# A change to a kernel

A Trainium2 kernel in Tile for eight cores. Each change is traced through the code before it is run; then its result is given, and at the end why.

## The inputs

From the reference program:

~~~python
D_MODEL = 1024
BATCH = 1
SEQ = 1024
DEPTH = 1
ATT_HEADS = 8
ATT_QK_DIM = 64
ATT_V_DIM = 2 * ATT_QK_DIM
ATT_QK_WIDTH = ATT_HEADS * 2 * ATT_QK_DIM
ATT_WIDTH = ATT_HEADS * ATT_V_DIM
Q_BLOCK = 128
REL_BUCKETS = 32
REL_MAX_DIST = 128
SSM_INNER = 2 * D_MODEL
SSM_HEAD_DIM = 64
SSM_HEADS = SSM_INNER // SSM_HEAD_DIM
SSM_GROUPS = 8
SSM_HEADS_PER_GROUP = SSM_HEADS // SSM_GROUPS
SSM_STATE = 128
SSM_CONV = 4
SSM_CHUNK = 256
SSM_CONV_DIM = SSM_INNER + 2 * SSM_GROUPS * SSM_STATE
N_BRANCH = 2
EPS = 1e-6
SPLITS = (ATT_QK_WIDTH, ATT_QK_WIDTH, ATT_WIDTH, ATT_WIDTH,
          SSM_INNER, SSM_CONV_DIM, SSM_HEADS, N_BRANCH * D_MODEL)
D_IN_PROJ = sum(SPLITS)
SPLIT_IDX = [int(v) for v in np.cumsum(SPLITS)[:-1]]
kernel_name = "hybrid_diffattn_mamba2_gated_parallel"
~~~

The reference program's inputs, by name, type and shape, before any split over the cores:

~~~text
x: bfloat16 [1, 1024, 1024]
g_pre: bfloat16 [1, 1024]
w_in: bfloat16 [1, 1024, 12320]
att_lambda_q1: bfloat16 [1, 64]
att_lambda_k1: bfloat16 [1, 64]
att_lambda_q2: bfloat16 [1, 64]
att_lambda_k2: bfloat16 [1, 64]
att_subln_g: bfloat16 [1, 128]
rel_bias: bfloat16 [32, 8]
conv_w: bfloat16 [1, 4, 4096]
conv_b: bfloat16 [1, 4096]
dt_bias: bfloat16 [1, 32]
a_log: bfloat16 [1, 32]
d_skip: bfloat16 [1, 32]
ssm_norm_g: bfloat16 [1, 2048]
w_att_proj: bfloat16 [1, 1024, 1024]
w_ssm_proj: bfloat16 [1, 2048, 1024]
w_out: bfloat16 [1, 1024, 1024]
g_post: bfloat16 [1, 1024]
~~~

## The kernel

This version passes the check below.

~~~python
import math
import ml_dtypes
import numpy as np
import concourse.bass as bass
from concourse import mybir
from concourse.libnrt import PhysicalAddress, logical_to_physical_core_id
from concourse.replica_groups import get_dma_mask_from_physical
BF = mybir.dt.bfloat16
F32 = mybir.dt.float32
AF = mybir.ActivationFunctionType
OP = mybir.AluOpType
AX = mybir.AxisListType
GROUPS = [list(range(8))]
EPS = 1e-6
NEG = -1e30
P = 128
LAMBDA_INIT = 0.8 - 0.6 * math.exp(-0.3 * 0)
OFF_Q, OFF_K, OFF_V, OFF_G = 0, 1024, 2048, 3072
OFF_Z, OFF_XS, OFF_B, OFF_C = 4096, 6144, 8192, 9216
OFF_DT, OFF_M = 10240, 10272
def input_shard_spec():
    return {}
def _bucket(n):
    nf = np.maximum(n, 1).astype(np.float32)
    large = 16 + (np.log(nf / np.float32(16)) / np.float32(math.log(8.0)) * np.float32(16)).astype(np.int32)
    large = np.minimum(large, 31)
    return np.where(n < 16, n, large)
def _constants():
    i = np.arange(P)
    ident = np.eye(P)
    flip = np.eye(P)[::-1]
    cbm = np.where(i[None, :] >= i[:, None], 0.25, 0.0)
    neg = np.where(i[None, :] >= i[:, None], 0.0, NEG)
    ones = np.ones((P, P))
    sel = np.zeros((P, 32))
    for r in range(96):
        sel[r, r % 32] = 1.0
    packed = np.concatenate([ident, flip, cbm, neg, ones, sel], axis=1)
    tri = np.where(i[None, :] >= i[:, None], 1.0, 0.0)
    packed32 = np.concatenate([tri, np.ones((P, P))], axis=1)
    m = np.arange(384)
    dist = 255 - m
    oh = np.zeros((33, 384))
    ok = dist >= 0
    b = _bucket(np.maximum(dist, 0))
    oh[b[ok], m[ok]] = 1.0
    oh[31, ok] -= 1.0
    oh[32, ~ok] = NEG
    return (
        packed.astype(np.float32).astype(ml_dtypes.bfloat16),
        packed32.astype(np.float32),
        oh.astype(np.float32).astype(ml_dtypes.bfloat16),
    )
def _routes(arm):
    me = arm.logical % 8
    base = arm.logical - me
    res = []
    for r in range(8):
        phys = logical_to_physical_core_id(base + r, arm.node_id_4)
        res.append((PhysicalAddress.from_phys(phys), get_dma_mask_from_physical(int(arm) % 128, phys)))
    return me, res
def _gather0(tc, every, mine, stream=None):
    with tc.collective(replica_groups=GROUPS, shared_outs=[every], sems=7, stream=stream) as cc:
        for arm in tc.SwitchCoreId([mybir.EngineType.Pool], n=128):
            me, routes = _routes(arm)
            if me:
                pa, mask = routes[0]
                cc.remote_dma_fused([bass.RemoteDMATransfer(
                    dma_engine_mask=mask,
                    src=mine,
                    dst=bass.Dst(every[:, me, :], rid=pa.rid, pnc=pa.pnc, write_sem=cc.sems[me - 1].sem),
                )])
            else:
                cc.wait_entry_barrier(synchronizes=[every])
                for r in range(1, 8):
                    cc.wait_inc(cc.sems[r - 1], bin(routes[r][1]).count("1"), acquire=[every[:, r, :]])
def kernel(tc, ins, outs):
    nc = tc.nc
    ins = {k: v[:] for k, v in ins.items()}
    pid = nc.partition_id()
    V, S, G, T = nc.vector, nc.scalar, nc.gpsimd, nc.tensor
    cbf_np, cf_np, oh_np = _constants()
    cbf_d = nc.inline_tensor(cbf_np, name="cbf")
    cf_d = nc.inline_tensor(cf_np, name="cf")
    oh_d = nc.inline_tensor(oh_np, name="oh")
    gvec_d = nc.dram_tensor("gvec", [1, 384], BF)
    x = ins["x"][0]
    w_in = ins["w_in"][0]
    out = outs[0][0]
    with (
        tc.sbuf_pool(name="cst", bufs=1) as cst,
        tc.sbuf_pool(name="wk", bufs=2) as wk,
        tc.psum_pool(name="ps", bufs=2) as ps,
        tc.psum_pool(name="ps1", bufs=1) as ps1,
        tc.psum_pool(name="ps4", bufs=4) as ps4,
    ):
        def mm(name="mm"):
            return ps.tile([P, 512], F32, name=name, tag="mm")
        def sm(shape, dt=F32, name="sm"):
            return ps1.tile(shape, dt, name=name, tag="sm")
        def tp(shape, dt=BF, name="tp"):
            return ps1.tile(shape, dt, name=name, tag="tp")
        with tc.block(schedule_with_timeline_sim=True):
            order = tc.manual_schedule(engines={mybir.EngineType.SP, mybir.EngineType.Pool})
            order.__enter__()
            SP, POOL = mybir.EngineType.SP, mybir.EngineType.Pool
            wr = w_in.rearrange("(k p) n -> p k n", p=P)
            def wslice(off, width):
                return wr[:, :, off:off + 8 * width][:, :, bass.ds(pid * width, width)]
            def crow(ap, off, width):
                return ap[:, off:off + 8 * width][:, bass.ds(pid * width, width)]
            x_sb = cst.tile([P, 8, 1024], BF, name="x_sb", tag="x16")
            gpr = cst.tile([8, P], BF, name="gpr")
            cbf = cst.tile([P, 672], BF, name="cbf")
            ident, flip = cbf[:, 0:128], cbf[:, 128:256]
            cbmask, negm = cbf[:, 256:384], cbf[:, 384:512]
            ones_bf, sel = cbf[:, 512:640], cbf[0:96, 640:672]
            cf = cst.tile([P, 256], F32, name="cf")
            tri, ones_f = cf[:, 0:128], cf[:, 128:256]
            w_big = cst.tile([P, 8, 1284], BF, name="w_big", tag="w20")
            w_q, w_k, w_vgd = w_big[:, :, 0:128], w_big[:, :, 128:256], w_big[:, :, 256:516]
            w_xbc, w_z = w_big[:, :, 516:1028], w_big[:, :, 1028:1284]
            rows = cst.tile([32, P], BF, name="rows")
            relc = cst.tile([33, 1], BF, name="relc")
            oh = cst.tile([33, 384], BF, name="oh")
            mhalf = cst.tile([P, 8], F32, name="mhalf")
            qz = cst.tile([P, 2, 1024], BF, name="qz", tag="qz4")
            lamv = cst.tile([P, 4, 64], BF, name="lamv")
            brow = cst.tile([P, 12], BF, name="brow")
            cbrow = cst.tile([P, 512], BF, name="cbrow")
            uT = cst.tile([P, 4, 1027], BF, name="uT", tag="u8")
            gsb = cst.tile([1, 384], BF, name="gsb")
            hank = cst.tile([P, 256], BF, name="hank")
            w_m = [cst.tile([P, 8, 1024], BF, name=f"w_m{j}", tag="x16" if j == 0 else "w_m1") for j in range(2)]
            w_ssm = cst.tile([P, 16, 1024], BF, name="w_ssm")
            x_own = cst.tile([64, 2, 1024], BF, name="x_own")
            xr = x.rearrange("(i p) d -> p i d", p=P)
            cw, cb_in = ins["conv_w"][0], ins["conv_b"]
            V.memset(relc[:], 1.0)
            V.memset(rows[:], 0.0)
            V.memset(qz[64:128, 0, :], 0.0)
            V.memset(qz[0:64, 1, :], 0.0)
            V.memset(cbrow[:], 0.0)
            V.memset(uT[:, :, 0:3], 0.0)
            for j in range(2):
                nc.scalar.dma_start(out=x_sb[:, j, :], in_=xr[:, j, :])
            G.memset(mhalf[:], -0.5)
            nc.gpsimd.dma_start(out=relc[0:32, :], in_=ins["rel_bias"][:, bass.ds(pid, 1)])
            nc.gpsimd.dma_start(out=rows[8:12, :], in_=crow(cw, 2048, 128))
            nc.gpsimd.dma_start(out=rows[12:16, :], in_=crow(cw, 3072, 128))
            for blk in range(2):
                nc.gpsimd.dma_start(out=rows[4 * blk:4 * blk + 4, :], in_=crow(cw, 0, 256)[:, blk * P:(blk + 1) * P])
            nc.sync.dma_start(out=ident, in_=cbf_d[:, 0:128])
            nc.sync.dma_start(out=oh[:], in_=oh_d[:])
            for j in range(2, 4):
                nc.sync.dma_start(out=x_sb[:, j, :], in_=xr[:, j, :])
            nc.sync.dma_start(out=gpr[:], in_=ins["g_pre"].rearrange("a (b c) -> (a b) c", c=P))
            nc.sync.dma_start(out=w_q, in_=wslice(OFF_Q, 128))
            nc.sync.dma_start(out=w_k, in_=wslice(OFF_K, 128))
            bank = ps1.tile([P, 512], F32, name="bank", tag="sm")
            warm = bank[:, 0:128]
            for j in range(44):
                T.matmul(warm, ident, ident, start=j == 0, stop=j == 43)
            gp_ps = tp([P, 8])
            T.transpose(gp_ps[:], gpr[:], ident[0:8, 0:8])
            gpre = cst.tile([P, 8], F32, name="gpre")
            V.tensor_copy(gpre[:], gp_ps[:])
            gps = bank[0:1, 0:384]
            T.matmul(gps, relc[:], oh[:], start=True, stop=True)
            S.copy(gsb[:], gps)
            for j in range(2):
                nc.sync.dma_start(out=x_sb[:, 4 + 2 * j:6 + 2 * j, :], in_=xr[:, 4 + 2 * j:6 + 2 * j, :])
            nc.sync.dma_start(out=gvec_d[:], in_=gsb[:])
            nc.sync.dma_start(out=w_vgd[:, :, 0:128], in_=wslice(OFF_V, 128))
            nc.sync.dma_start(out=w_vgd[:, :, 128:256], in_=wslice(OFF_G, 128))
            base = gvec_d[:]
            han_ap = bass.AP(base.tensor, base.offset, [[1, P], [1, 256]])
            nc.sync.dma_start(out=hank[:], in_=han_ap)
            nc.sync.dma_start(out=cbf[:, 128:672], in_=cbf_d[:, 128:672])
            for j, nm in enumerate(("dt_bias", "a_log", "d_skip")):
                nc.sync.dma_start(out=brow[:, 4 * j:4 * j + 4], in_=ins[nm][:, bass.ds(pid * 4, 4)].to_broadcast([P, 4]))
            nc.sync.dma_start(out=w_vgd[:, :, 256:260], in_=wslice(OFF_DT, 4))
            nc.sync.dma_start(out=w_xbc[:, :, 384:512], in_=wslice(OFF_C, 128))
            nc.sync.dma_start(out=w_xbc[:, :, 256:384], in_=wslice(OFF_B, 128))
            nc.sync.dma_start(out=w_xbc[:, :, 0:256], in_=wslice(OFF_XS, 256))
            nc.sync.dma_start(out=cbrow[0:1, 0:256], in_=crow(cb_in, 0, 256))
            nc.sync.dma_start(out=cbrow[0:1, 256:384], in_=crow(cb_in, 2048, 128))
            nc.sync.dma_start(out=cbrow[0:1, 384:512], in_=crow(cb_in, 3072, 128))
            nc.sync.dma_start(out=cf[:], in_=cf_d[:])
            nc.sync.dma_start(out=w_z, in_=wslice(OFF_Z, 256))
            for g in range(2):
                nc.sync.dma_start(out=x_own[:, g, :], in_=x[512 * g:512 * g + 512, :][bass.ds(pid * 64, 64), :])
            for j in range(2):
                nc.sync.dma_start(out=w_m[j][:], in_=wr[:, :, OFF_M + 1024 * j:OFF_M + 1024 * j + 1024])
            for j in range(2):
                nc.sync.dma_start(out=w_ssm[:, 8 * j:8 * j + 8], in_=ins["w_ssm_proj"][0].rearrange("(k p) n -> p k n", p=P)[:, 8 * j:8 * j + 8])
            xss = cst.tile([P, 8], F32, name="xss")
            xrs = cst.tile([P, 8], F32, name="xrs")
            hT = cst.tile([P, 8, 1024], BF, name="hT", tag="h16")
            kT = cst.tile([P, 1024], BF, name="kT")
            v_sb = cst.tile([P, 8, P], BF, name="v_sb")
            gs = cst.tile([P, 8, P], BF, name="gs")
            dtr = cst.tile([P, 8, 4], F32, name="dtr")
            def norm_half(h):
                tiles = [ps4.tile([P, 2, 512], BF, name="tx", tag="S") for _ in range(4)]
                for pair in range(2):
                    i0 = 4 * h + 2 * pair
                    junk = wk.tile([P, 1024], BF, name="junk", tag="p0")
                    S.activation(junk[:], x_sb[:, i0, :], AF.Square, accum_out=xss[:, i0:i0 + 1])
                    junk2 = wk.tile([P, 1024], BF, name="junk2", tag="am")
                    if h:
                        S.activation(junk2[:], x_sb[:, i0 + 1, :], AF.Square, accum_out=xss[:, i0 + 1:i0 + 2])
                    else:
                        V.tensor_tensor_reduce(junk2[:], x_sb[:, i0 + 1, :], x_sb[:, i0 + 1, :], 1.0, 0.0, OP.mult, OP.add, xss[:, i0 + 1:i0 + 2])
                    V.tensor_scalar(xrs[:, i0:i0 + 2], xss[:, i0:i0 + 2], 1.0 / 1024, EPS, OP.mult, OP.add)
                    G.tensor_tensor(xrs[:, i0:i0 + 2], xrs[:, i0:i0 + 2], mhalf[:, 0:2], OP.pow)
                    for i in (i0, i0 + 1):
                        xn = wk.tile([P, 1024], BF, name="xn", tag="p1")
                        V.tensor_scalar(xn[:], x_sb[:, i, :], xrs[:, i:i + 1], None, OP.mult)
                        c = (i % 4) * P
                        for k in range(8):
                            T.transpose(tiles[k // 2][:, k % 2, c:c + P], xn[:, k * P:(k + 1) * P], ident)
                for k in range(8):
                    dst = hT[:, k, h * 512:h * 512 + 512]
                    if k % 3 == 1:
                        S.activation(dst, tiles[k // 2][:, k % 2, :], AF.Copy, scale=gpre[:, k:k + 1])
                    else:
                        V.tensor_scalar(dst, tiles[k // 2][:, k % 2, :], gpre[:, k:k + 1], None, OP.mult)
            def qk_half(h):
                sl = slice(h * 512, h * 512 + 512)
                pq = mm()
                for k in range(8):
                    T.matmul(pq[:], w_q[:, k, :], hT[:, k, sl], start=k == 0, stop=k == 7)
                V.tensor_scalar(qz[0:64, 0, sl], pq[0:64, :], 0.125, None, OP.mult)
                S.mul(qz[64:128, 1, sl], pq[64:128, :], 0.125)
                pk = mm()
                for k in range(8):
                    T.matmul(pk[:], w_k[:, k, :], hT[:, k, sl], start=k == 0, stop=k == 7)
                S.copy(kT[:, sl], pk[:])
            def vgd(i):
                pv = mm()
                for k in range(8):
                    T.matmul(pv[:, 0:260], hT[:, k, i * P:(i + 1) * P], w_vgd[:, k, :], start=k == 0, stop=k == 7)
                S.copy(v_sb[:, i, :], pv[:, 0:128])
                th = wk.tile([P, P], BF, name="thg")
                S.activation(th[:], pv[:, 128:256], AF.Tanh, scale=0.5)
                V.scalar_tensor_tensor(gs[:, i, :], th[:], 1.0, pv[:, 128:256], OP.add, OP.mult)
                V.tensor_tensor(dtr[:, i, :], pv[:, 256:260], brow[:, 0:4], OP.add)
            hTo = cst.tile([P, 8, 2, 64], BF, name="hTo")
            sendA = cst.tile([P, 8, 3, 64], BF, name="sendA")
            sendO = cst.tile([P, 8, 64], BF, name="sendO")
            sendY = cst.tile([P, 8, 2, 64], BF, name="sendY")
            recvA = cst.tile([P, 8, 192], BF, name="recvA")
            recvO = cst.tile([P, 8, 64], BF, name="recvO")
            recvY = cst.tile([P, 8, 128], BF, name="recvY")
            def attend(i):
                n = (i + 1) * P
                pr = []
                st = wk.tile([P, 16], F32, name="st")
                for c in range(2):
                    pc = wk.tile([P, 1024], BF, name=f"p{c}", tag=f"p{c}")
                    sps = []
                    for a in range(0, n, 512):
                        e = min(n, a + 512)
                        lo = max(a, n - 256)
                        sp = ps4.tile([P, 512], F32, name="sp", tag="S")
                        T.matmul(sp[:, 0:e - a], qz[:, c, i * P:(i + 1) * P], kT[:, a:e], start=True, stop=lo >= e)
                        if lo < e:
                            T.matmul(sp[:, lo - a:e - a], flip, hank[:, 256 - n + lo:256 - n + e], start=False, stop=True)
                        j = 2 * len(sps) + c
                        V.tensor_reduce(st[:, j:j + 1], sp[:, 0:e - a], AX.X, OP.max, negate=True)
                        sps.append((sp, a, e))
                    nm = st[:, c:c + 1]
                    if len(sps) == 2:
                        nm = st[:, 4 + c:5 + c]
                        V.tensor_tensor(nm, st[:, c:c + 1], st[:, 2 + c:3 + c], OP.min)
                    for j, (sp, a, e) in enumerate(sps):
                        q = 6 + 2 * j + c
                        S.activation(pc[:, a:e], sp[:, 0:e - a], AF.Exp, bias=nm, accum_out=st[:, q:q + 1])
                    pr.append(pc)
                s0, s1 = st[:, 6:7], st[:, 7:8]
                if n > 512:
                    V.tensor_tensor(st[:, 10:12], st[:, 6:8], st[:, 8:10], OP.add)
                    s0, s1 = st[:, 10:11], st[:, 11:12]
                V.reciprocal(st[:, 12:13], s1)
                V.scalar_tensor_tensor(st[:, 12:13], st[:, 12:13], s0, nlam, OP.mult, OP.mult)
                am = wk.tile([P, 1024], BF, name="am", tag="am")
                V.scalar_tensor_tensor(am[:, 0:n], pr[1][:, 0:n], st[:, 12:13], pr[0][:, 0:n], OP.mult, OP.add)
                apx = tp([P, 8, P])
                aT = wk.tile([P, 8, P], BF, name="aT")
                for kb in range(i + 1):
                    T.transpose(apx[:, kb, :], am[:, kb * P:(kb + 1) * P], ident)
                S.copy(aT[:, 0:i + 1, :], apx[:, 0:i + 1, :])
                po = bank[:, 0:128]
                for kb in range(i + 1):
                    T.matmul(po, aT[:, kb, :], v_sb[:, kb, :], start=kb == 0, stop=kb == i)
                osq = wk.tile([P, P], BF, name="osq")
                S.activation(osq[:], po, AF.Square, scale=P ** -0.5, accum_out=st[:, 13:14])
                V.scalar_tensor_tensor(st[:, 14:15], s0, EPS, s0, OP.mult, OP.mult)
                V.tensor_tensor(st[:, 14:15], st[:, 14:15], st[:, 13:14], OP.add)
                G.tensor_tensor(st[:, 15:16], st[:, 14:15], mhalf[:, 0:1], OP.pow)
                og = wk.tile([P, P], BF, name="og")
                V.scalar_tensor_tensor(og[:], po, st[:, 15:16], gs[:, i, :], OP.mult, OP.mult)
                ot = bank[:, 128:192].bitcast(BF)
                T.transpose(ot, og[:], ident)
                od = sendA[:, 2 * i:2 * i + 2, 0, :] if i < 4 else sendO[:, 2 * i - 8:2 * i - 6, :]
                V.tensor_scalar(od, ot.rearrange("p (a b) -> p a b", a=2), sg[:], None, OP.mult)
            bc = cst.tile([P, 2, 1024], BF, name="bc")
            BT, CT = bc[:, 0, :], bc[:, 1, :]
            btk = cst.tile([P, 8, P], BF, name="btk")
            def xbc_half(h):
                sl = slice(h * 512, h * 512 + 512)
                for blk in (3, 2, 0, 1):
                    pu = mm()
                    for k in range(8):
                        T.matmul(pu[:], w_xbc[:, k, blk * P:(blk + 1) * P], hT[:, k, sl], start=k == 0, stop=k == 7)
                    S.copy(uT[:, blk, 3 + h * 512:3 + h * 512 + 512], pu[:])
                for blk in (3, 2):
                    pc = mm()
                    for tap in range(4):
                        T.matmul(pc[:], diag[:, 4 * blk + tap, :], uT[:, blk, tap + h * 512:tap + h * 512 + 512], start=tap == 0, stop=False)
                    T.matmul(pc[:].rearrange("p (a b) -> p a b", a=4), cbrow[:, blk * P:(blk + 1) * P], ones_bf.unsqueeze(1).to_broadcast([P, 4, P]), start=False, stop=True)
                    th = wk.tile([P, 512], BF, name="thc")
                    S.activation(th[:], pc[:], AF.Tanh, scale=0.5)
                    V.scalar_tensor_tensor(bc[:, blk - 2, sl], th[:], 1.0, pc[:], OP.add, OP.mult)
                bps2 = tp([P, 4, P])
                for i in range(4):
                    T.transpose(bps2[:, i, :], BT[:, (4 * h + i) * P:(4 * h + i + 1) * P], ident)
                S.copy(btk[:, 4 * h:4 * h + 4, :], bps2[:])
            zs = cst.tile([P, 8, 256], BF, name="zs")
            state = cst.tile([P, 4, 64], F32, name="state")
            def bc64(ap):
                return ap.unsqueeze(2).to_broadcast([P, 4, 64])
            def zproj(i):
                pz = mm()
                for k in range(8):
                    T.matmul(pz[:, 0:256], hT[:, k, i * P:(i + 1) * P], w_z[:, k, :], start=k == 0, stop=k == 7)
                th = wk.tile([P, 256], BF, name="thz")
                S.activation(th[:], pz[:, 0:256], AF.Tanh, scale=0.5)
                V.scalar_tensor_tensor(zs[:, i, :], th[:], 1.0, pz[:, 0:256], OP.add, OP.mult)
            stbs = {}
            def chunk(i):
                sb = ps4.tile([P, 512], F32, name="sb", tag="S")
                sa = ps4.tile([P, 512], F32, name="sa", tag="S")
                px, pcb, pl = sb[:, 0:256], sb[:, 256:384], sa[:]
                py, pst, off = sa[:, 0:256], sb[:, 0:256], sb[:, 256:512]
                tk = slice(i * P, i * P + P)
                T.matmul(px, ones_bf, cbrow[:, 0:256], start=True, stop=False)
                for blk in range(2):
                    for tap in range(4):
                        T.matmul(px[:, blk * P:(blk + 1) * P], uT[:, blk, tap + i * P:tap + i * P + P], diag[:, 4 * blk + tap, :], start=False, stop=blk == 1 and tap == 3)
                th = wk.tile([P, 256], BF, name="thx")
                S.activation(th[:], px, AF.Tanh, scale=0.5)
                xs = wk.tile([P, 4, 64], BF, name="xs")
                V.scalar_tensor_tensor(xs[:].rearrange("p a b -> p (a b)"), th[:], 1.0, px, OP.add, OP.mult)
                XE = wk.tile([P, 4, 64], BF, name="XE")
                G.tensor_tensor(XE[:], xs[:], bc64(xe[:, i, :]), OP.mult)
                X = wk.tile([P, 4, 64], BF, name="X")
                V.tensor_tensor(X[:], xs[:], bc64(xw[:, i, :]), OP.mult)
                T.matmul(pcb, BT[:, tk], CT[:, tk], start=True, stop=True)
                cbt = wk.tile([P, P], BF, name="cbt")
                S.mul(cbt[:], pcb, 0.25)
                T.matmul(pl.rearrange("p (a b) -> p a b", a=4), ident, negm.unsqueeze(1).to_broadcast([P, 4, P]), start=True, stop=False)
                for h in range(4):
                    j = 4 * i + h
                    T.matmul(pl[:, h * P:(h + 1) * P], sel[:, j:j + 1].to_broadcast([96, P]), rh[:], start=False, stop=h == 3)
                L = wk.tile([P, 4, P], BF, name="L")
                for h in range(4):
                    j = 4 * i + h
                    S.activation(L[:, h, :], pl[:, h * P:(h + 1) * P], AF.Exp, bias=nacs[:, j:j + 1])
                if i > 0:
                    ead = wk.tile([P, 4, P], BF, name="ead")
                    idiag(ead[:], ea[:, i, :])
                    T.matmul(off, CT[:, tk], stbs[i - 1][:].rearrange("p a b -> p (a b)"), start=True, stop=True)
                    co = wk.tile([P, 4, 64], BF, name="co")
                    S.copy(co[:].rearrange("p a b -> p (a b)"), off)
                if i < 7:
                    T.matmul(pst, btk[:, i, :], XE[:].rearrange("p a b -> p (a b)"), start=True, stop=True)
                    stf = state[:].rearrange("p a b -> p (a b)")
                    if i == 0:
                        V.tensor_copy(stf, pst)
                    else:
                        G.tensor_tensor(state[:], state[:], bc64(etot[:, i, :]), OP.mult)
                        V.tensor_tensor(stf, stf, pst, OP.add)
                    stb = stbs[i] = wk.tile([P, 4, 64], BF, name="stb")
                    S.copy(stb[:].rearrange("p a b -> p (a b)"), stf)
                M = wk.tile([P, 4, P], BF, name="M")
                V.tensor_tensor(M[:], L[:], cbt[:].unsqueeze(1).to_broadcast([P, 4, P]), OP.mult)
                for h in range(4):
                    pyh = py[:, h * 64:h * 64 + 64]
                    T.matmul(pyh, dskd[:, h, :], xs[:, h, :], start=h == 0, stop=False)
                for h in range(4):
                    pyh = py[:, h * 64:h * 64 + 64]
                    T.matmul(pyh, M[:, h, :], X[:, h, :], start=False, stop=i == 0 and h == 3)
                if i > 0:
                    for h in range(4):
                        pyh = py[:, h * 64:h * 64 + 64]
                        T.matmul(pyh, ead[:, h, :], co[:, h, :], start=False, stop=h == 3)
                y2 = wk.tile([P, 256], BF, name="y2")
                V.tensor_tensor(y2[:], py, zs[:, i, :], OP.mult)
                ys = wk.tile([P, 256], BF, name="ys")
                sy = wk.tile([P, 2], F32, name="sy")
                S.activation(ys[:], y2[:], AF.Square, scale=1.0 / 16, accum_out=sy[:, 0:1])
                V.tensor_scalar(sy[:, 0:1], sy[:, 0:1], 4 * EPS, None, OP.add)
                G.tensor_tensor(sy[:, 1:2], sy[:, 0:1], mhalf[:, 0:1], OP.pow)
                yn = wk.tile([P, 256], BF, name="yn")
                V.tensor_scalar(yn[:], y2[:], sy[:, 1:2], None, OP.mult)
                yp = bank[:, 256 + 128 * (i % 2):384 + 128 * (i % 2)].bitcast(BF).rearrange("p (a b) -> p a b", a=2)
                for blk in range(2):
                    T.transpose(yp[:, blk, :], yn[:, blk * P:(blk + 1) * P], ident)
                yd = sendA[:, 2 * i:2 * i + 2, 1:3, :] if i < 4 else sendY[:, 2 * i - 8:2 * i - 6, :, :]
                for blk in range(2):
                    V.tensor_scalar(yd[:, :, blk, :], yp[:, blk, :].rearrange("p (a b) -> p a b", a=2), prm[:, 16 + blk:17 + blk], None, OP.mult)
            gate = cst.tile([P, 2, 2, 512], BF, name="gate")
            mf = cst.tile([P, 2, 512], BF, name="mf", tag="u8")
            fin = cst.tile([64, 2, 1024], BF, name="fin", tag="qz4")
            fs = cst.tile([64, 4], F32, name="fs")
            def gates(g, j):
                pg = mm()
                for ct in range(8):
                    for k in range(8):
                        T.matmul(pg[:, ct * 64:ct * 64 + 64], w_m[j][:, k, ct * P:ct * P + P], hTo[:, k, g, :], start=ct == 0 and k == 0, stop=ct == 7 and k == 7)
                S.activation(gate[:, g, j, :], pg[:], AF.Tanh, scale=0.5)
            def yatt(g):
                src = recvO if g else recvA
                pa = mm()
                for ct in range(8):
                    for k in range(8):
                        T.matmul(pa[:, ct * 64:ct * 64 + 64], w_att[:, k, ct * P:ct * P + P], src[:, k, 0:64], start=ct == 0 and k == 0, stop=ct == 7 and k == 7)
                V.scalar_tensor_tensor(mf[:, g, :], gate[:, g, 0, :], 1.0, pa[:], OP.add, OP.mult)
            mixT = cst.tile([P, 2, 8, 64], BF, name="mixT")
            def yssm(g, half):
                src, c0 = (recvY, 0) if g else (recvA, 64)
                pb = mm()
                for ct in range(4):
                    cc = 4 * half + ct
                    for k in range(16):
                        o = c0 + 64 * (k % 2)
                        T.matmul(pb[:, ct * 64:ct * 64 + 64], w_ssm[:, k, cc * P:cc * P + P], src[:, k // 2, o:o + 64], start=ct == 0 and k == 0, stop=ct == 3 and k == 15)
                sl = slice(256 * half, 256 * half + 256)
                mb = wk.tile([P, 256], BF, name="mb", tag="thz")
                V.scalar_tensor_tensor(mb[:], gate[:, g, 1, sl], 1.0, pb[:, 0:256], OP.add, OP.mult)
                V.tensor_tensor(mixT[:, g, 4 * half:4 * half + 4, :].rearrange("p a b -> p (a b)"), mb[:], mf[:, g, sl], OP.add)
            def wout(g):
                uT = wk.tile([P, 8, 64], BF, name="uTo", tag="am")
                sq = wk.tile([P, 8, 64], BF, name="sqo", tag="p0")
                pfs = [mm(), mm()]
                for half in range(2):
                    pf = pfs[half]
                    for ct in range(4):
                        cc = 4 * half + ct
                        for k in range(8):
                            T.matmul(pf[:, ct * 64:ct * 64 + 64], w_out[:, k, cc * P:cc * P + P], mixT[:, g, k, :], start=ct == 0 and k == 0, stop=ct == 3 and k == 7)
                    hs = slice(4 * half, 4 * half + 4)
                    V.tensor_tensor(uT[:, hs, :], pf[:, 0:256].rearrange("p (a b) -> p a b", a=4), prm[:, 20 + 4 * half:24 + 4 * half].unsqueeze(2).to_broadcast([P, 4, 64]), OP.mult)
                    S.activation(sq[:, hs, :], pf[:, 0:256].rearrange("p (a b) -> p a b", a=4), AF.Square, scale=1.0 / 32)
                up = tp([P, 8, P])
                for ct in range(8):
                    T.transpose(up[0:64, ct, :], uT[:, ct, :], ident)
                ss = bank[0:64, 192 + g:193 + g]
                for ct in range(8):
                    T.matmul(ss, sq[:, ct, :], ones_bf[:, 0:1], start=ct == 0, stop=ct == 7)
                V.tensor_scalar(fs[:, 2 * g:2 * g + 1], ss, 4 * EPS, None, OP.add)
                return up
            def finish(g, up):
                rs = fs[:, 2 * g + 1:2 * g + 2]
                G.tensor_tensor(rs, fs[:, 2 * g:2 * g + 1], mhalf[0:64, 0:1], OP.pow)
                V.scalar_tensor_tensor(fin[:, g, 0:512], up[0:64, 0:4, :].rearrange("p a b -> p (a b)"), rs, x_own[:, g, 0:512], OP.mult, OP.add)
                sc = wk.tile([64, 512], BF, name="sc", tag="thc")
                S.activation(sc[:], up[0:64, 4:8, :].rearrange("p a b -> p (a b)"), AF.Copy, scale=rs)
                V.tensor_tensor(fin[:, g, 512:1024], sc[:], x_own[:, g, 512:1024], OP.add)
            def low(f, *a):
                with tc.high_priority(offset=-300):
                    f(*a)
            norm_half(0)
            nc.gpsimd.dma_start(out=rows[16:18, :], in_=crow(ins["ssm_norm_g"], 0, 256).rearrange("a (b c) -> (a b) c", c=P))
            nc.gpsimd.dma_start(out=rows[18:19, :], in_=ins["att_subln_g"])
            nc.gpsimd.dma_start(out=rows[20:28, :], in_=ins["g_post"].rearrange("a (b c) -> (a b) c", c=P))
            for j, nm in enumerate(("att_lambda_q1", "att_lambda_k1", "att_lambda_q2", "att_lambda_k2")):
                nc.gpsimd.dma_start(out=lamv[:, j, :], in_=ins[nm].to_broadcast([P, 64]))
            lam = cst.tile([P, 4], F32, name="lam")
            lscr = cst.tile([P, 64], F32, name="lscr")
            for j in range(2):
                V.tensor_tensor_reduce(lscr[:], lamv[:, 2 * j, :], lamv[:, 2 * j + 1, :], 1.0, 0.0, OP.mult, OP.add, lam[:, j:j + 1])
            S.activation(lam[:, 0:2], lam[:, 0:2], AF.Exp)
            V.tensor_tensor(lam[:, 2:3], lam[:, 1:2], lam[:, 0:1], OP.subtract)
            V.tensor_scalar(lam[:, 3:4], lam[:, 2:3], LAMBDA_INIT, None, OP.subtract)
            nlam = lam[:, 3:4]
            qk_half(0)
            for i in range(4): vgd(i)
            norm_half(1)
            prow_ps = tp([P, 32])
            T.transpose(prow_ps[:], rows[:], ident[0:32, 0:32])
            prm = cst.tile([P, 32], F32, name="prm")
            V.tensor_copy(prm[:], prow_ps[:])
            sg = cst.tile([P, 1], F32, name="sg")
            V.tensor_scalar(sg[:], prm[:, 18:19], 0.5 * (1.0 - LAMBDA_INIT), None, OP.mult)
            diag = cst.tile([P, 16, P], BF, name="diag")
            for j in (12, 13, 14, 15, 8, 9, 10, 11, 0, 1, 2, 3, 4, 5, 6, 7):
                G.tensor_scalar(diag[:, j, :], ident, prm[:, j:j + 1], None, OP.mult)
            order.__exit__(None, None, None)
            order = tc.manual_schedule(engines={mybir.EngineType.SP})
            order.__enter__()
            attend(0)
            attend(1)
            qk_half(1)
            for i in range(4, 8): vgd(i)
            for g in range(2):
                G.tensor_copy(hTo[:, :, g, :], hT[:, :, 512 * g:512 * g + 512][:, :, bass.ds(pid * 64, 64)])
            dt = cst.tile([P, 8, 4], F32, name="dt")
            S.activation(dt[:], dtr[:], AF.Softplus)
            aneg = cst.tile([P, 4], F32, name="aneg")
            S.activation(aneg[:], brow[:, 4:8], AF.Exp)
            adt = cst.tile([P, 8, 4], F32, name="adt")
            V.scalar_tensor_tensor(adt[:], dt[:], -1.0, aneg[:].unsqueeze(1).to_broadcast([P, 8, 4]), OP.mult, OP.mult)
            adt3 = cst.tile([P, 96], F32, name="adt3")
            adtf = adt[:].rearrange("p a b -> p (a b)")
            for r in range(3):
                V.tensor_copy(adt3[:, 32 * r:32 * r + 32], adtf)
            acp = bank[:, 192:256]
            T.matmul(bank[:, 192:224], tri, adtf, start=True, stop=True)
            T.matmul(bank[:, 224:256], ones_f, adtf, start=True, stop=True)
            acs = cst.tile([P, 64], F32, name="acs")
            V.tensor_copy(acs[:], acp)
            nacs = cst.tile([P, 32], F32, name="nacs")
            V.tensor_scalar(nacs[:], acs[:, 0:32], -1.0, None, OP.mult)
            eat = cst.tile([P, 64], F32, name="eat")
            S.activation(eat[:], acs[:], AF.Exp)
            ea = eat[:, 0:32].rearrange("p (a b) -> p a b", b=4)
            etot = eat[:, 32:64].rearrange("p (a b) -> p a b", b=4)
            dte = cst.tile([P, 32], F32, name="dte")
            V.tensor_tensor(dte[:], acs[:, 32:64], acs[:, 0:32], OP.subtract)
            S.activation(dte[:], dte[:], AF.Exp)
            xw = cst.tile([P, 8, 4], F32, name="xw")
            V.tensor_scalar(xw[:], dt[:], 0.5, None, OP.mult)
            xe = cst.tile([P, 8, 4], F32, name="xe")
            V.scalar_tensor_tensor(xe[:].rearrange("p a b -> p (a b)"), dte[:], 0.125, dt[:].rearrange("p a b -> p (a b)"), OP.mult, OP.mult)
            dsk = cst.tile([P, 4], F32, name="dsk")
            V.tensor_scalar(dsk[:], brow[:, 8:12], 0.5, None, OP.mult)
            def idiag(out_ap, ap):
                G.tensor_tensor(out_ap, ident.unsqueeze(1).to_broadcast([P, 4, P]), ap.unsqueeze(2).to_broadcast([P, 4, P]), OP.mult)
            dskd = cst.tile([P, 4, P], BF, name="dskd")
            idiag(dskd[:], dsk[:])
            rps = bank[0:96, 256:384]
            T.matmul(rps, adt3[:], tri, start=True, stop=True)
            rf = cst.tile([96, P], F32, name="rf")
            V.tensor_copy(rf[:], rps)
            rh = cst.tile([96, P], BF, name="rh")
            V.tensor_copy(rh[:], rf[:])
            V.tensor_tensor(rf[:], rf[:], rh[:], OP.subtract)
            rm = cst.tile([96, P], BF, name="rm")
            V.tensor_copy(rm[:], rf[:])
            V.tensor_tensor(rf[:], rf[:], rm[:], OP.subtract)
            V.tensor_copy(rh[32:64, :], rm[32:64, :])
            V.tensor_copy(rh[64:96, :], rf[64:96, :])
            attend(2)
            attend(3)
            xbc_half(0)
            attend(4)
            zproj(0)
            zproj(1)
            chunk(0)
            attend(5)
            chunk(1)
            xbc_half(1)
            attend(6)
            low(zproj, 2)
            low(zproj, 3)
            chunk(2)
            for i in range(4, 8): low(zproj, i)
            chunk(3)
            w_att = cst.tile([P, 8, 1024], BF, name="w_att", tag="w20")
            nc.sync.dma_start(out=w_att[:], in_=ins["w_att_proj"][0].rearrange("(k p) n -> p k n", p=P))
            w_out = cst.tile([P, 8, 1024], BF, name="w_out", tag="h16")
            nc.sync.dma_start(out=w_out[:], in_=ins["w_out"][0].rearrange("(k p) n -> p k n", p=P))
            with tc.collective(replica_groups=GROUPS, shared_outs=[recvA[:], recvO[:], recvY[:]], sems=3) as cc:
                def exchange(j, dst, src):
                    inc = cc.remote_dma_broadcast_einops(dst, src, remote_sem=cc.sems[j], rearrange="R P S F -> S P R F")
                    cc.wait_inc(cc.sems[j], inc, acquire=[dst])
                exchange(0, recvA[:], sendA[:].rearrange("p a b c -> p a (b c)"))
                attend(7)
                exchange(1, recvO[:], sendO[:])
                for g in range(2):
                    for j in range(2): low(gates, g, j)
                chunk(4)
                chunk(5)
                low(yatt, 0)
                for half in range(2): low(yssm, 0, half)
                chunk(6)
                chunk(7)
                exchange(2, recvY[:], sendY[:].rearrange("p a b c -> p a (b c)"))
            up = wout(0)
            finish(0, up)
            yatt(1)
            for half in range(2): yssm(1, half)
            up = wout(1)
            order.__exit__(None, None, None)
        order = tc.manual_schedule(engines={POOL, SP})
        order.__enter__()
        every = [w_m[g][0:64] for g in range(2)]
        _gather0(tc, every[0], fin[:, 0, :])
        finish(1, up)
        _gather0(tc, every[1], fin[:, 1, :], "second")
        nc.sync.dma_start(out=out[0:64, :], in_=fin[:, 0, :])
        nc.sync.dma_start(out=out[64:512, :].rearrange("(r p) d -> p r d", p=64), in_=every[0][:, 1:8, :])
        nc.sync.dma_start(out=out[512:576, :], in_=fin[:, 1, :])
        for r in (1, 4, 2, 5, 3, 6, 7):
            nc.sync.dma_start(out=out[512 + r * 64:576 + r * 64, :], in_=every[1][:, r, :])
        order.__exit__(None, None, None)
~~~

## The check

Each version is built for the chip and then run in the instruction-level simulator with its race detector on. The run must end, and the outputs must be finite and agree with the reference within bounds. A version can fail by a data race, a semaphore race, a deadlock, NaN or inf, wrong values, a read of memory that it has not written, or a refusal by the build. The simulator fills memory that was never written with NaN and refuses most reads of bytes that still belong to an earlier tile. Tile gives a tile its slot at its first write; tiles of one tag take their slots in the order in which the code first writes them, while other ready work may be reordered; a deadlock over slots is found when the kernel is built.

## Change 1, to the kernel above

~~~diff
--- before.py
+++ after.py
@@ -339,12 +339,9 @@
                 S.activation(th[:], pz[:, 0:256], AF.Tanh, scale=0.5)
                 V.scalar_tensor_tensor(zs[:, i, :], th[:], 1.0, pz[:, 0:256], OP.add, OP.mult)
             stbs = {}
-            def chunk(i):
-                sb = ps4.tile([P, 512], F32, name="sb", tag="S")
-                sa = ps4.tile([P, 512], F32, name="sa", tag="S")
-                px, pcb, pl = sb[:, 0:256], sb[:, 256:384], sa[:]
-                py, pst, off = sa[:, 0:256], sb[:, 0:256], sb[:, 256:512]
-                tk = slice(i * P, i * P + P)
+            xdone = {}
+            def xconv(i):
+                px = mm()[:, 0:256]
                 T.matmul(px, ones_bf, cbrow[:, 0:256], start=True, stop=False)
                 for blk in range(2):
                     for tap in range(4):
@@ -357,13 +354,20 @@
                 G.tensor_tensor(XE[:], xs[:], bc64(xe[:, i, :]), OP.mult)
                 X = wk.tile([P, 4, 64], BF, name="X")
                 V.tensor_tensor(X[:], xs[:], bc64(xw[:, i, :]), OP.mult)
+                xdone[i] = xs, XE, X
+            def chunk(i):
+                xs, XE, X = xdone.pop(i)
+                sb = ps4.tile([P, 512], F32, name="sb", tag="S")
+                sa = ps4.tile([P, 512], F32, name="sa", tag="S")
+                pcb, pl = sb[:, 256:384], sa[:]
+                py, pst, off = sa[:, 0:256], sb[:, 0:256], sb[:, 256:512]
+                tk = slice(i * P, i * P + P)
                 T.matmul(pcb, BT[:, tk], CT[:, tk], start=True, stop=True)
                 cbt = wk.tile([P, P], BF, name="cbt")
-                S.mul(cbt[:], pcb, 0.25)
-                T.matmul(pl.rearrange("p (a b) -> p a b", a=4), ident, negm.unsqueeze(1).to_broadcast([P, 4, P]), start=True, stop=False)
+                V.tensor_tensor(cbt[:], pcb, cbmask, OP.mult)
                 for h in range(4):
                     j = 4 * i + h
-                    T.matmul(pl[:, h * P:(h + 1) * P], sel[:, j:j + 1].to_broadcast([96, P]), rh[:], start=False, stop=h == 3)
+                    T.matmul(pl[:, h * P:(h + 1) * P], sel[:, j:j + 1].to_broadcast([96, P]), rh[:], start=h == 0, stop=h == 3)
                 L = wk.tile([P, 4, P], BF, name="L")
                 for h in range(4):
                     j = 4 * i + h
@@ -385,7 +389,7 @@
                     stb = stbs[i] = wk.tile([P, 4, 64], BF, name="stb")
                     S.copy(stb[:].rearrange("p a b -> p (a b)"), stf)
                 M = wk.tile([P, 4, P], BF, name="M")
-                V.tensor_tensor(M[:], L[:], cbt[:].unsqueeze(1).to_broadcast([P, 4, P]), OP.mult)
+                V.scalar_tensor_tensor(M[:], L[:], 1.0, cbt[:].unsqueeze(1).to_broadcast([P, 4, P]), OP.min, OP.mult)
                 for h in range(4):
                     pyh = py[:, h * 64:h * 64 + 64]
                     T.matmul(pyh, dskd[:, h, :], xs[:, h, :], start=h == 0, stop=False)
@@ -421,9 +425,11 @@
                     for k in range(8):
                         T.matmul(pg[:, ct * 64:ct * 64 + 64], w_m[j][:, k, ct * P:ct * P + P], hTo[:, k, g, :], start=ct == 0 and k == 0, stop=ct == 7 and k == 7)
                 S.activation(gate[:, g, j, :], pg[:], AF.Tanh, scale=0.5)
+            def big(g):
+                return ps4.tile([P, 512], F32, name="tail", tag="S") if g else mm()
             def yatt(g):
                 src = recvO if g else recvA
-                pa = mm()
+                pa = big(g)
                 for ct in range(8):
                     for k in range(8):
                         T.matmul(pa[:, ct * 64:ct * 64 + 64], w_att[:, k, ct * P:ct * P + P], src[:, k, 0:64], start=ct == 0 and k == 0, stop=ct == 7 and k == 7)
@@ -431,7 +437,7 @@
             mixT = cst.tile([P, 2, 8, 64], BF, name="mixT")
             def yssm(g, half):
                 src, c0 = (recvY, 0) if g else (recvA, 64)
-                pb = mm()
+                pb = big(g)
                 for ct in range(4):
                     cc = 4 * half + ct
                     for k in range(16):
@@ -444,7 +450,7 @@
             def wout(g):
                 uT = wk.tile([P, 8, 64], BF, name="uTo", tag="am")
                 sq = wk.tile([P, 8, 64], BF, name="sqo", tag="p0")
-                pfs = [mm(), mm()]
+                pfs = [big(1), big(1)]
                 for half in range(2):
                     pf = pfs[half]
                     for ct in range(4):
@@ -553,22 +559,26 @@
             V.tensor_tensor(rf[:], rf[:], rm[:], OP.subtract)
             V.tensor_copy(rh[32:64, :], rm[32:64, :])
             V.tensor_copy(rh[64:96, :], rf[64:96, :])
+            xbc_half(0)
+            xconv(0)
             attend(2)
+            chunk(0)
+            xconv(1)
             attend(3)
-            xbc_half(0)
-            attend(4)
             zproj(0)
             zproj(1)
-            chunk(0)
+            chunk(1)
+            xconv(2)
+            attend(4)
+            zproj(2)
+            xbc_half(1)
+            chunk(2)
+            xconv(3)
+            zproj(3)
             attend(5)
-            chunk(1)
-            xbc_half(1)
-            attend(6)
-            low(zproj, 2)
-            low(zproj, 3)
-            chunk(2)
             for i in range(4, 8): low(zproj, i)
             chunk(3)
+            xconv(4)
             w_att = cst.tile([P, 8, 1024], BF, name="w_att", tag="w20")
             nc.sync.dma_start(out=w_att[:], in_=ins["w_att_proj"][0].rearrange("(k p) n -> p k n", p=P))
             w_out = cst.tile([P, 8, 1024], BF, name="w_out", tag="h16")
@@ -578,15 +588,20 @@
                     inc = cc.remote_dma_broadcast_einops(dst, src, remote_sem=cc.sems[j], rearrange="R P S F -> S P R F")
                     cc.wait_inc(cc.sems[j], inc, acquire=[dst])
                 exchange(0, recvA[:], sendA[:].rearrange("p a b c -> p a (b c)"))
+                attend(6)
+                chunk(4)
+                xconv(5)
+                low(gates, 0, 0)
                 attend(7)
                 exchange(1, recvO[:], sendO[:])
-                for g in range(2):
-                    for j in range(2): low(gates, g, j)
-                chunk(4)
                 chunk(5)
+                xconv(6)
+                low(gates, 0, 1)
+                chunk(6)
+                xconv(7)
+                for j in range(2): low(gates, 1, j)
                 low(yatt, 0)
                 for half in range(2): low(yssm, 0, half)
-                chunk(6)
                 chunk(7)
                 exchange(2, recvY[:], sendY[:].rearrange("p a b c -> p a (b c)"))
             up = wout(0)
~~~

### Trace

1. The hunks in order.
 - `chunk` splits into `xconv(i)` and `chunk(i)`. `px` moves from bank `sb` (tag "S") to a bank of tag "mm", and `xs, XE, X` pass through `xdone`.
 - `cbt` becomes `V.tensor_tensor(cbt[:], pcb, cbmask, OP.mult)`. The `negm` matmul goes, and the `sel` matmuls start at `h == 0`.
 - `M` becomes a min with 1.0 followed by a multiply.
 - `big(g)` gives tag "S" banks to `yatt(1)`, `yssm(1, half)` and `wout`.
 - The calls of `xbc_half`, `xconv`, `attend`, `chunk`, `zproj` and `gates` are reordered, before and inside the collective.

2. Does `px` have the right written bits in its new bank? `T.matmul(px, ones_bf, cbrow[:, 0:256], start=True, stop=False)` covers columns 0 to 255. The sixteen-tap loop below it accumulates: blk 0 into 0:128, blk 1 into 128:256, with stop at blk 1 tap 3. By the Trainium skill on PSUM, the starting matmul clears the bank's bits and sets those of its own columns, so the taps add. The bank is a fresh "mm" tile that no other group uses, so this holds.

3. Does `pl` survive without the `negm` matmul? At h = 0 the start clears all 512 columns' bits and writes 0:128. At h = 1, 2 and 3 the matmul writes 128:256, 256:384 and 384:512 without start. Those bits are clear, so each overwrites, and nothing old is added. `py` later starts in the same bank, at columns 0:256, and the tile's read history orders it after the four Exp reads of `pl`. Closed.

4. Is the causal mask kept? `cbm` is 0.25 where column ≥ row and 0 elsewhere, so `cbt` carries both the old factor 0.25 and the mask. In the masked entries the exponent is acs[t] − acs[s] with t < s, which is not negative, so `L` can be large or even inf in bf16. `OP.min` with 1.0 brings it to 1, and 1 times 0 is 0. In kept entries the exponent is at most 0 up to rounding, so min changes almost nothing. Operands: `pcb` is the only PSUM input of the VectorE multiply, and `cbmask` and `cbt` start at partition 0. Legal. Whether the simulator objects to an intermediate inf is not decided by the printed lines.

5. Bank `sb` now holds `pcb` 256:384, `off` 256:512 and `pst` 0:256. Does `off` overwrite `pcb` too early? `off` starts after the read into `cbt` in code order, and the same tile's history orders them. `pst` starts next and clears bits only; `off` is already a finished group, so its data stays. Closed.

6. Do two slots of `xs`, `XE` and `X` suffice? The sequence is xconv 0, chunk 0, xconv 1, chunk 1, and so on to xconv 7, chunk 7. Each `xconv(i+1)` follows the code of `chunk(i)`, so a third tile waits only for a chunk already traced. No cycle appears.

7. Does each `xconv` find its `uT` columns? Half 0 writes 3 to 514, and the memset wrote 0 to 2. `xconv(0)` reads 0 to 130; `xconv(3)` reads up to 3 + 384 + 127 = 514, so half 0 suffices. `xconv(4)` reads 512 to 642, and `xbc_half(1)` stands before `chunk(2)`. `diag`, `xe`, `xw`, `rh` and `dskd` are written above the new calls. `btk` and `bc` for chunk 0 come from `xbc_half(0)`. Closed.

8. Does each `chunk(i)` find `zs[:, i, :]`? Its reader is `V.tensor_tensor(y2[:], py, zs[:, i, :], OP.mult)`. Its only writer is in `zproj(i)`: `V.scalar_tensor_tensor(zs[:, i, :], th[:], 1.0, pz[:, 0:256], OP.add, OP.mult)`. The new order reads `xbc_half(0)`, `xconv(0)`, `attend(2)`, `chunk(0)`, `xconv(1)`, `attend(3)`, `zproj(0)`, `zproj(1)`, `chunk(1)`. For i = 1 the writer is ahead. For i = 2, `zproj(2)` precedes `chunk(2)`; for i = 3, `zproj(3)` precedes `chunk(3)`; 4 to 7 precede `chunk(4)`. For i = 0 the reader comes first. In the old order `zproj(0)` stood before `chunk(0)`.

9. Can something else fill `zs[:, 0, :]` first? `zs = cst.tile([P, 8, 256], BF, name="zs")` has its own tag in a one-buffer pool, and no memset or DMA names it. Nor can reordering rescue it: Tile derives dependencies from code order, so the later `zproj(0)` write must follow the earlier read. At `chunk(0)` the tile has had no write at all, so it does not even have a slot by a first write. The read is of bytes that nobody has written under this name; were it to run, NaN would enter `y2`, `ys` and `sendA`.

10. The remaining places: `big(1)` takes "S" banks after the chunks, two at once in `wout` out of four slots. `exchange(0)` needs `sendA` from attends 0 to 3 and chunks 0 to 3, all traced before it. `exchange(1)` needs `sendO` from attends 4 to 7, likewise traced. `w_att` takes the slot of `w_big` after `zproj(7)`, the last use of `w_z`. No second fault is found.

11. The forecast rests on `chunk(0)` reading `zs[:, 0, :]` ahead of its only writer. This is certain on every schedule, and it comes before any question over inf in `L`. A read of unwritten memory is expected, with NaN as the next most likely form of the report.

Verdict before the run: it reads memory that it has not written, or goes out of bounds (chance of passing: 3 in 100).

### Result

The version read memory that it had not written, or went out of bounds.

~~~text
concourse.bass_interp.WorkerFailure: Worker process crashed during simulation: 1 (exit code 1), 2 (exit code 1), 3 (exit code 1), 4 (exit code 1), 5 (exit code 1), 6 (exit code 1), 7 (exit code 1), 8 (exit code 1)
Worker 1 raised RuntimeError: Attempt to read data for sbuf tensor zs_252 (id: 43) accessed memory that's uninitialized
(The other workers' errors are in this exception's `raised`, and on stderr.)
~~~

## Trying a fix

Steps 8 and 9 found this fault. The unwritten tensor `zs_252` in the message is `zs`, whose slice 0 `chunk(0)` reads for `y2` ahead of `zproj(0)`. The repair must put that call before `chunk(0)`; chunks 1 to 7 already have their writers ahead.

~~~diff
--- before.py
+++ after.py
@@ -563,8 +563,8 @@
             xconv(0)
             attend(2)
+            zproj(0)
             chunk(0)
             xconv(1)
             attend(3)
-            zproj(0)
             zproj(1)
             chunk(1)
~~~

With `zproj(0)` ahead, `zs[:, 0, :]` is written before `y2` reads it. No tile or byte is added; the "mm" banks pass from `xconv(0)` to `zproj(0)` to `xconv(1)`, each with its readers in between. What the first fault may hide is an inf in `L` before `OP.min`, or a new TensorE order in `bank`, where a transpose could clear bits inside the `po` group. Both seem less likely than a pass. Chance of passing: 83 in 100.

The patched version produced NaN or inf.

~~~text
concourse.bass_interp.WorkerFailure: Worker process crashed during simulation: 1 (exit code 1), 2 (exit code 1), 3 (exit code 1), 4 (exit code 1), 8 (exit code 1)
Worker 1 raised bass_rust.NonfiniteError: dt.float32@sa_1303_set+384:[[512, 128], [1, 128]]_acted has 7 nonfinite elements, 0.042724609375%
(The other workers' errors are in this exception's `raised`, and on stderr.)
~~~

### A second try, on top of the first

The run shows the first fault gone; one that it hid now shows, which step 4 left undecided. The message names tile `sa`, offset 384, 128 columns: the h = 3 slice of `pl`, read by `S.activation(L[:, h, :], ...)`. Its 7 nonfinite elements are 7 of 128 × 128, or 0.0427%. Where column t lies before row s, acs[t] − acs[s] is positive and can overflow Exp. The dropped `negm` matmul had added −1e30 there; `OP.min` in `M` acts only after Exp. A repair must bound the exponent before Exp, in all four heads. Adding `nacs` and taking the min with 0 on VectorE, in place in `pl`, does so and keeps the matmul out. A new float32 SBUF tile would cost space.

~~~diff
--- before.py
+++ after.py
@@ -372,5 +372,7 @@
                 for h in range(4):
                     j = 4 * i + h
-                    S.activation(L[:, h, :], pl[:, h * P:(h + 1) * P], AF.Exp, bias=nacs[:, j:j + 1])
+                    plh = pl[:, h * P:(h + 1) * P]
+                    V.tensor_scalar(plh, plh, nacs[:, j:j + 1], 0.0, OP.add, OP.min)
+                    S.activation(L[:, h, :], plh, AF.Exp)
                 if i > 0:
                     ead = wk.tile([P, 4, P], BF, name="ead")
~~~

Each exponent is now at most 0, so `L` lies between 0 and 1; kept entries change only by rounding, and `cbmask` still zeroes the rest. The write is float32 with one PSUM input, and `py` later starts its own group, so written bits are unharmed. No space is added. The new risks are a pointer and an immediate in one `tensor_scalar`, and a changed schedule around the transposes in `bank`; a pass remains likely. Chance of passing: 84 in 100.

The patched version passed the check.

The pass bears out both causes: `zs[:, 0, :]` is written before its read, and the exponents are at most 0 before Exp. The patched version was not run on a chip. The patch cures both faults and keeps the `negm` matmul out, at the price of four more VectorE instructions in each `chunk`. `OP.min` in `M` is now redundant. The clamp was not tested without the moved `zproj(0)`.

## Why change 1 failed

Tile takes dependencies from the order in which the code is traced, so a write that the code places after a read is held behind that read and cannot supply it. The rule comes from code order together with the check's statement on unwritten memory. Before the change, `zproj(0)` stood ahead of `chunk(0)`.

The second rule is that a bound placed after Exp does not keep Exp's own result finite, and the check refuses a nonfinite result of Exp at the instruction that produces it. Before the change, `negm` lowered the masked exponents ahead of Exp.

A chip would be harmed by the first fault too: `y2` for the first 128 positions would be multiplied by whatever bytes lay in that SBUF slot, and the result goes from every core through slices 0 and 1 of `sendA` to cores 0 and 1. The second fault is a different case: by the arithmetic of `M`, a masked inf becomes 1 under `OP.min` and then 0 by `cbt`, so a chip would likely give the same masked products without the clamp. What the clamp surely removes is the nonfinite value at which the check stops. Neither was run on a chip.

The trace in hindsight. The forecast was right, and by the right cause. Steps 8 and 9 decided it: step 8 set the calls against the reads of `zs[:, i, :]` and found only i = 0 unserved, and step 9 ruled out another writer and any rescue by reordering.

Four steps have a false clause. Step 2 speaks of a "sixteen-tap loop"; the loop in `xconv` runs two blocks of four taps, which is eight matmuls. Step 9 goes too far with "it does not even have a slot by a first write" at `chunk(0)`; the message reports the read at run time on an sbuf tensor, so the program was built and the tile had a place. Step 10 ends with "No second fault is found"; the run of the first try shows one in the Exp. Step 11 puts the read "before any question over inf in `L`"; `y2` reads `py`, whose matmuls read `M`, so the Exp and the min of `chunk(0)` run ahead of the read of `zs`.

Step 4 had the right doubt and left it open; the run of the first try settles it. Its arithmetic, min with 1 and then times 0, would give 0 even for inf, but the simulator stops at the Exp. Worker 1 had passed the Exps of `chunk(0)` before it stopped on `zs` in the first run, so its overflow likely belongs to a later chunk. The patched version bounds the exponent first and passes.

To carry over. When calls of helper functions are reordered, list for each helper the slices it reads and check that the call writing each one, first index included, still comes earlier in the code. When a mask moves from before an Exp to after it, check that the unmasked exponents cannot overflow.
